# A change to a kernel

A Trainium2 kernel in Tile. Each change is traced through the code before it is run; then its result is given, and at the end why.

## The inputs

From the reference program:

~~~python
D_MODEL = 1024
BATCH = 1
SEQ = 1024
DEPTH = 1
CHUNK = 64
N_META = 16
Q_BLOCK = 128
D_MIX = D_MODEL
FOX_HEADS = 8
FOX_HEAD_DIM = 64
FOX_WIDTH = FOX_HEADS * FOX_HEAD_DIM
HG_HEADS = 4
HG_EXPAND = 128
HG_HEAD_V = (D_MIX - FOX_WIDTH) // HG_HEADS
HG_K = HG_HEADS * HG_EXPAND
HG_V = HG_HEADS * HG_HEAD_V
D_FF = -(-8 * D_MODEL // (3 * 256)) * 256
EPS = 1e-6
MASK_VALUE = -1e30
LOG_F_MIN = -30.0
IN_SIZES = (FOX_WIDTH, FOX_WIDTH, FOX_WIDTH, FOX_HEADS, HG_K, HG_K, HG_V, HG_V)
IN_COLS = sum(IN_SIZES)
kernel_name = "hymba_fox_hgrn2_hybrid_trunk"
_drawn_inputs = setup_inputs
def setup_inputs(seed: int = 0) -> dict:
    key = jax.random.key(seed)
    ks = jax.random.split(key, 14)
    nrm = lambda k, shape, s: jax.random.normal(k, shape, jnp.float32) * s
    return {
        "x": nrm(ks[0], (BATCH, SEQ, D_MODEL), 1.0),
        "meta": nrm(ks[1], (N_META, D_MODEL), 1.0),
        "norm_mix_w": 1.0 + nrm(ks[2], (DEPTH, D_MODEL), 0.02),
        "w_in": nrm(ks[3], (DEPTH, D_MODEL, IN_COLS), D_MODEL ** -0.5),
        "fox_f_bias": 2.0 + nrm(ks[4], (DEPTH, FOX_HEADS), 0.5),
        "hgrn_lb_raw": nrm(ks[5], (DEPTH, HG_K), 1.0),
        "hgrn_norm_w": 1.0 + nrm(ks[6], (DEPTH, HG_HEAD_V), 0.02),
        "w_out": nrm(ks[7], (DEPTH, D_MIX, D_MODEL), D_MIX ** -0.5),
        "norm_ffn_w": 1.0 + nrm(ks[8], (DEPTH, D_MODEL), 0.02),
        "w_ffn_gate": nrm(ks[9], (DEPTH, D_MODEL, D_FF), D_MODEL ** -0.5),
        "w_ffn_up": nrm(ks[10], (DEPTH, D_MODEL, D_FF), D_MODEL ** -0.5),
        "w_ffn_down": nrm(ks[11], (DEPTH, D_FF, D_MODEL), D_FF ** -0.5),
        "norm_final_w": 1.0 + nrm(ks[12], (D_MODEL,), 0.02),
    }
def setup_inputs(seed=0):
    import zlib
    import numpy as np
    out = dict(_drawn_inputs(seed))
    spreads = {}
    factors = {'meta': 3.198,
     'norm_mix_w': 3.728,
     'hgrn_norm_w': 6.38,
     'norm_ffn_w': 12.284,
     'norm_final_w': 8.34}
    for name, (base, spread) in spreads.items():
        noise = np.random.default_rng([zlib.crc32(name.encode()), seed]).standard_normal(out[name].shape)
        drawn = base * np.exp(spread * noise) if base else spread * noise
        out[name] = __import__('jax').numpy.asarray(drawn.astype(out[name].dtype))
    for name, factor in factors.items():
        out[name] = (out[name] * factor).astype(out[name].dtype)
    return out
~~~

## The kernel

This version passes the check below.

~~~python
from contextlib import ExitStack
import concourse.bass as bass
import concourse.tile as tile
from concourse import mybir
from concourse._compat import with_exitstack
from concourse.masks import make_identity
F32 = mybir.dt.float32
F32R = mybir.dt.float32r
I32 = mybir.dt.int32
AF = mybir.ActivationFunctionType
ALU = mybir.AluOpType
AX = mybir.AxisListType
PSUM = bass.MemoryType.PSUM
DRAM = bass.MemoryType.DRAM
P = 128
D = 1024
KT = D // P
META = 16
SEQ = 1024
L = META + SEQ
NT = SEQ // P
HEADS = 8
HD = 64
HGH = 4
DFF = 2816
FT = DFF // P
EPS = 1e-6
BIG = 1e30
ECLAMP = 2.0 ** 60
HF_MIN = -41.0
DIRECT = 0
ORDER = (0, 1, 4, 2, 5, 3, 6, 7)
XJ = 0
WO1 = (4, 5, 6, 7)
WO2 = (0, 1, 2, 3)
WTAGS = ("w_st", "w_st", "w_hi", "w_lo")
WARM = 12
LOG_F_MIN = -30.0
C_FQ, C_FK, C_FV, C_FF, C_HQ, C_HF, C_HI, C_HG = 0, 512, 1024, 1536, 1544, 2056, 2568, 3080
def f32(ap):
    return ap.bitcast(F32)
@with_exitstack
def hybrid_trunk(
    ctx: ExitStack,
    tc: tile.TileContext,
    x: bass.AP,
    meta: bass.AP,
    norm_mix_w: bass.AP,
    w_in: bass.AP,
    fox_f_bias: bass.AP,
    hgrn_lb_raw: bass.AP,
    hgrn_norm_w: bass.AP,
    w_out: bass.AP,
    norm_ffn_w: bass.AP,
    w_ffn_gate: bass.AP,
    w_ffn_up: bass.AP,
    w_ffn_down: bass.AP,
    norm_final_w: bass.AP,
    out: bass.AP,
):
    nc = tc.nc
    vec, act, pool, pe, sync = nc.vector, nc.scalar, nc.gpsimd, nc.tensor, nc.sync
    act.preload_act_table_set("natural_log_exp_and_others")
    dram = ctx.enter_context(tc.tile_pool(name="dram", bufs=1, space=DRAM))
    v_dram = dram.tile([NT + 1, P, HEADS, P], F32, name="v_dram")
    hv_dram = dram.tile([NT + 1, P, HGH * P], F32, name="hv_dram")
    nl_dram = dram.tile([HEADS, L], F32, name="nl_dram")
    mix_dram = dram.tile([KT, P, SEQ], F32, name="mix_dram")
    QN = ("A11", "A12", "A22", "S1", "S2", "S3", "S4")
    h_q = {n: [dram.tile([2, P, 512], F32, name=f"{n}_{d}") for d in range((FT // 2 + 1) // 2)] for n in QN}
    h_dram = dram.tile([NT, P, D], F32, name="h_dram")
    left = lambda name, bufs=1: tc.tile_pool(name=name, bufs=bufs, side="left")
    right = lambda name, bufs=1: tc.tile_pool(name=name, bufs=bufs, side="right")
    w2h_pool, norm_pool = right("w2h"), right("norm", 2)
    w2h, npool = w2h_pool.__enter__(), norm_pool.__enter__()
    xm = npool.tile([P, D], F32, name="xt", tag="xt", bufs=3)
    sync.dma_start(out=xm[:META], in_=meta)
    wb = npool.tile([P, D], F32, name="wb", bufs=1)
    sync.dma_start(out=wb, in_=norm_mix_w[0, :].partition_broadcast(P))
    const = ctx.enter_context(left("const"))
    ident = const.tile([P, P], F32, name="ident")
    make_identity(nc, ident)
    zero = const.tile([P, P], F32, name="zero")
    pool.memset(zero, 0.0)
    small = ctx.enter_context(left("small", 4))
    def rstd(ss, n, rows, width):
        v = small.tile([P, 8], F32, name="rs_v", tag="rs_v")[:rows, :width]
        y = small.tile([P, 8], F32, name="rs_y", tag="rs_y")[:rows, :width]
        t = small.tile([P, 8], F32, name="rs_t", tag="rs_t")[:rows, :width]
        vec.tensor_scalar(v, ss, 1.0 / n, EPS, ALU.mult, ALU.add)
        act.activation(y, v, AF.Ln)
        act.activation(y, y, AF.Exp, scale=-0.5)
        vec.tensor_mul(t, y, y)
        vec.tensor_mul(t, t, v)
        vec.tensor_scalar(t, t, -0.5, 1.5, ALU.mult, ALU.add)
        vec.tensor_mul(y, y, t)
        return y
    w1 = ctx.enter_context(left("w1", 2))
    uT_pool = left("uT")
    uT = uT_pool.__enter__()
    u = (uT.tile([P, KT, L], F32R, name="u_hi"), uT.tile([P, KT, L], F32R, name="u_lo"))
    psg = ctx.enter_context(tc.tile_pool(name="psg", bufs=2, space=PSUM))
    ps_pool = tc.tile_pool(name="ps", bufs=2, space=PSUM)
    ps = ps_pool.__enter__()
    def bank(tag, bufs=None):
        return (psg if tag in ("g", "o") else ps).tile([P, 512], F32, name=tag, tag=tag, **({"bufs": bufs} if bufs else {}))
    dense = lambda: bank("dense", 3)
    hold = []
    def later(ins):
        for h_ in hold:
            after(ins, h_)
        return ins
    def split(hi, lo, src, engine=None):
        later(act.copy(hi, src))
        return later((engine or vec).tensor_sub(lo, src, f32(hi)))
    def norm_transpose(u, xt, rows, wb, xn_pool, col):
        xn = xn_pool.tile([P, D], F32, name="xn", tag="xn")
        junk = xn
        ss = small.tile([P, 1], F32, name="ss", tag="ss")
        act.activation(junk[:rows], xt[:rows], AF.Square, accum_out=ss[:rows])
        r = rstd(ss[:rows], D, rows, 1)
        vec.scalar_tensor_tensor(xn[:rows], xt[:rows], r, wb[:rows], ALU.mult, ALU.mult)
        for g in range(2):
            pt = bank("tr")
            p3 = pt.rearrange("p (k t) -> p k t", t=P)
            for k in range(4):
                pe.transpose(p3[:, k, :rows], xn[:rows, (4 * g + k) * P:(4 * g + k + 1) * P], ident[:rows, :rows])
            hi = u[0][:, 4 * g:4 * g + 4, col:col + rows]
            act.copy(hi, p3[:, :, :rows])
            vec.tensor_sub(u[1][:, 4 * g:4 * g + 4, col:col + rows], p3[:, :, :rows], f32(hi))
    def load_m(c0, wsrc, engine=None):
        st = w1.tile([P, KT, P], F32, name="w_st", tag="w_st")
        sync.dma_start(out=st, in_=wsrc.rearrange("(k p) c -> p k c", p=P)[:, :, c0:c0 + P])
        hi = w1.tile([P, KT, P], F32R, name="w_hi", tag="w_hi")
        lo = w1.tile([P, KT, P], F32R, name="w_lo", tag="w_lo")
        split(hi, lo, st, engine)
        return hi, lo
    def after(ins, other):
        tc.add_manual_dep(ins.ins, other.ins.name,
                          mybir.DependencyInfo(mybir.DependencyClass.NoSync, mybir.DependencyReason.DATA), reason="order")
    def mm3(o, ah, al, bh, bl, first=True, last=True, skip=False):
        pe.matmul(o, lhsT=ah, rhs=bh, start=first, stop=False, skip_group_check=skip)
        pe.matmul(o, lhsT=ah, rhs=bl, start=False, stop=False, skip_group_check=skip)
        pe.matmul(o, lhsT=al, rhs=bh, start=False, stop=last, skip_group_check=skip)
    def form1(u, w, c0, n):
        o = dense()
        hi, lo = w
        for k in range(KT):
            mm3(o[:, :n], hi[:, k, :], lo[:, k, :], u[0][:, k, c0:c0 + n], u[1][:, k, c0:c0 + n], k == 0, k == KT - 1)
        return o[:, :n]
    FULL = ((0, 348), (348, 346), (694, 346))
    REAL = ((META, 512), (META + 512, 512))
    def load_w2(pool_, c0, n, name, tags=("w_st",) * 4, between=None):
        res = []
        for j in range(4):
            st = w1.tile([P, 2, n], F32, name="w_st", tag=tags[j])
            sync.dma_start(out=st, in_=w_in[0, j * 256:(j + 1) * 256, c0:c0 + n].rearrange("(k p) c -> p k c", p=P))
            hi = pool_.tile([P, 2, n], F32R, name=f"{name}h{j}", bufs=1)
            lo = pool_.tile([P, 2, n], F32R, name=f"{name}l{j}", bufs=1)
            if between:
                between(j)
            split(hi, lo, st)
            res.append((hi, lo))
        return res
    def form2(w, col, c0, n, rows=P):
        o = dense()
        for k in range(KT):
            wh, wl = w[k // 2]
            mm3(o[:rows, :n], u[0][:, k, col:col + rows], u[1][:, k, col:col + rows],
                wh[:, k % 2, c0:c0 + n], wl[:, k % 2, c0:c0 + n], k == 0, k == KT - 1)
        return o
    TILES = [(NT, META, 0)] + [(t, P, META + t * P) for t in range(NT)]
    with ExitStack() as norm_ctx:
        norm_ctx.callback(w2h_pool.__exit__, None, None, None)
        norm_ctx.callback(norm_pool.__exit__, None, None, None)
        whi = None
        def hi_tile(slot, rows, col):
            o = form2(whi, col, 0, 512, rows)
            hvt = npool.tile([P, HGH * P], F32, name="hvt", tag="hvt")
            act.copy(hvt[:rows], o[:rows])
            sync.dma_start(out=hv_dram[slot, :rows], in_=hvt[:rows])
        xts = {0: xm}
        def load_x(i):
            xts[i] = npool.tile([P, D], F32, name="xt", tag="xt", bufs=3)
            sync.dma_start(out=xts[i], in_=x[0, TILES[i][0] * P:(TILES[i][0] + 1) * P, :])
        for i, (slot, rows, col) in enumerate(TILES):
            if i == 0:
                wu = bank("o", 1)
                for _ in range(WARM):
                    pe.matmul(wu[:, :P], lhsT=zero, rhs=zero, start=True, stop=True)
                whi = load_w2(w2h, C_HI, 512, "whi", WTAGS, lambda j: load_x(1) if j == XJ else None)
            else:
                if i not in xts:
                    load_x(i)
            xt = xts[i]
            norm_transpose(u, xt, rows, wb, npool, col)
            if i:
                hi_tile(*TILES[i - 1])
        hi_tile(*TILES[-1])
    fbias = const.tile([P, HEADS], F32, name="fbias")
    sync.dma_start(out=fbias, in_=fox_f_bias[0, :].partition_broadcast(P))
    lbraw = const.tile([P, HGH], F32, name="lbraw")
    sync.dma_start(out=lbraw, in_=hgrn_lb_raw[0, :].rearrange("(h p) -> p h", p=P))
    hnw = const.tile([P, 1], F32, name="hnw")
    sync.dma_start(out=hnw, in_=hgrn_norm_w[0, :].rearrange("(p o) -> p o", o=1))
    lbe = const.tile([P, HGH], F32, name="lbe")
    vec.tensor_sub(lbe, lbraw, lbraw)
    act.activation(lbe, lbe, AF.Exp)
    lbs = const.tile([P, HGH], F32, name="lbs")
    vec.reciprocal(lbs, lbe)
    vec.tensor_mul(lbs, lbs, lbe)
    lb = const.tile([P, HGH], F32, name="lb")
    vec.tensor_sub(lb, lbs, lbs)
    omlb = const.tile([P, HGH], F32, name="omlb")
    vec.tensor_scalar(omlb, lb, -1.0, 1.0, ALU.mult, ALU.add)
    lnomlb = const.tile([P, HGH], F32, name="lnomlb")
    act.activation(lnomlb, omlb, AF.Ln)
    fv_pool = left("fv", 2)
    fv = fv_pool.__enter__()
    hg_pool = right("hg", 2)
    hg = hg_pool.__enter__()
    def keep(t, pattern, base, cm):
        pool.affine_select(out=t, in_=t, pattern=pattern, compare_op=ALU.is_ge, fill=0.0, base=base, channel_multiplier=cm)
    mbase = hg.tile([P, P], F32, name="mbase", bufs=1)
    pool.memset(mbase, 1.0)
    mb3 = mbase.rearrange("p (a b) -> p a b", b=4)
    keep(mb3, [[4, 32], [1, 4]], 0, -1)
    keep(mb3, [[-4, 32], [0, 4]], 0, 1)
    mlev = {}
    for lev in (4, 8, 16):
        m = hg.tile([P, 256], F32, name=f"mlev{lev}", bufs=1)
        pool.memset(m, 1.0)
        m4 = m.rearrange("p (c a b) -> p c a b", c=4, b=lev)
        keep(m4, [[0, 4], [-2 * lev, 64 // lev], [0, lev]], 0, 1)
        keep(m4, [[0, 4], [2 * lev, 64 // lev], [0, lev]], lev - 1, -1)
        mlev[lev] = m.bitcast(I32).rearrange("p (a b) -> p a b", b=lev)
    reset4 = hg.tile([P, 512], F32, name="reset4", bufs=1)
    pool.memset(reset4, 1.0)
    pool.memset(reset4.rearrange("p (a b) -> p a b", b=4)[:, :, 0:1], 0.0)
    def fox_v(wv, z, tiles):
        for slot, rows, col in tiles:
            oa = form2(wv, col, 0, 256, rows)
            ob = form2(wv, col, 256, 264, rows)
            vt = fv.tile([P, HEADS, P], F32R, name="vt", tag="vt")
            for g, o in ((0, oa), (1, ob)):
                src = o[:rows, 0:256].rearrange("p (h d) -> p h d", d=HD)
                act.copy(vt[:rows, 4 * g:4 * g + 4, 0:HD], src)
                vec.tensor_sub(vt[:rows, 4 * g:4 * g + 4, HD:P], src, f32(vt[:rows, 4 * g:4 * g + 4, 0:HD]))
            sync.dma_start(out=v_dram[slot, :rows], in_=f32(vt[:rows]))
            vec.tensor_add(z[:rows, slot, :], ob[:rows, 256:264], fbias[:rows])
    def fox_gates(z):
        az = fv.tile([P, NT + 1, HEADS], F32, name="az", bufs=1)
        act.activation(az, z, AF.Abs)
        act.activation(az, az, AF.Exp, scale=-1.0)
        act.activation(az, az, AF.Ln, bias=1.0)
        vec.tensor_scalar(z, z, 0.0, None, ALU.min)
        vec.tensor_sub(z, z, az)
        nlT = fv.tile([HEADS, L], F32, name="nlT", tag="vt")
        for (dst, slots) in ((0, (NT,)), (META, (0, 1, 2, 3)), (META + 512, (4, 5, 6, 7))):
            pt = bank("tr")
            rows = META if slots[0] == NT else P
            for j, s in enumerate(slots):
                pe.transpose(pt[:HEADS, j * P:j * P + rows], z[:rows, s, :], ident[:rows, :rows])
            act.copy(nlT[:, dst:dst + rows * len(slots)], pt[:HEADS, :rows * len(slots)])
        resetg = fv.tile([HEADS, L], F32, name="resetg", tag="vt")
        pool.memset(resetg, 1.0)
        for g in range(1, 4):
            pool.memset(resetg[:, META + 256 * g:META + 256 * g + 1], 0.0)
        vec.tensor_tensor_scan(nlT, resetg, nlT, 0.0, ALU.mult, ALU.add)
        sync.dma_start(out=nl_dram, in_=nlT)
    def hgrn_proj(h):
        g = hg.tile([P, L], F32, name="hg_g", tag="hg_g")
        nk = hg.tile([P, L], F32, name="hg_n", tag="hg_n")
        w = load_m(C_HF + h * P, w_in[0])
        for c0, n in FULL:
            o = form1(u, w, c0, n)
            xs = hg.tile([P, 512], F32, name="gx", tag="gx", bufs=1)[:, :n]
            e = hg.tile([P, 512], F32, name="ge", tag="ge")[:, :n]
            l = hg.tile([P, 512], F32, name="gs", tag="gs")[:, :n]
            gc = g[:, c0:c0 + n]
            vec.tensor_scalar(xs, o, HF_MIN, None, ALU.max)
            act.activation(e, xs, AF.Exp, scale=-1.0)
            act.activation(l, e, AF.Ln, bias=1.0)
            act.activation(gc, e, AF.Ln, bias=1.0, scale=lb[:, h:h + 1])
            vec.tensor_sub(gc, gc, l)
            vec.tensor_scalar(gc, gc, LOG_F_MIN, None, ALU.max)
            vec.scalar_tensor_tensor(nk[:, c0:c0 + n], xs, lnomlb[:, h:h + 1], l, ALU.subtract, ALU.add)
        qs, sgs = [], []
        for (c, sc, tag, lst) in ((C_HQ, float(P) ** -0.5, "hg_q", qs), (C_HG, 1.0, "hg_s", sgs)):
            w = load_m(c + h * P, w_in[0])
            for c0, n in REAL:
                o = form1(u, w, c0, n)
                e = hg.tile([P, 512], F32, name="ge", tag="ge")
                s = hg.tile([P, 512], F32, name="gs", tag="gs")
                act.activation(e, o, AF.Exp, scale=-1.0)
                pool.tensor_scalar(e, e, ECLAMP, 0.0, ALU.min, ALU.max)
                act.activation(s, e, AF.Ln, bias=1.0)
                act.activation(s, s, AF.Exp, scale=-1.0)
                q = hg.tile([P, 512], F32, name=tag, tag=tag)
                vec.scalar_tensor_tensor(q, o, sc, s, ALU.mult, ALU.mult)
                lst.append(q)
        return g, nk, qs, sgs
    def hgrn_compute(h, g, nk, qs, sgs):
        hv = hg.tile([P, NT + 1, P], F32, name="hv", tag="hv", bufs=1)
        sync.dma_start(out=hv[:, :NT, :], in_=hv_dram[:NT, :, h * P:(h + 1) * P].rearrange("t p c -> p t c"))
        sync.dma_start(out=hv[:META, NT, :], in_=hv_dram[NT, :META, h * P:(h + 1) * P])
        pm = hg.tile([P, META], F32, name="pm", tag="pm")
        vec.tensor_tensor_scan(pm, reset4[:, 1:2].to_broadcast([P, META]), g[:, :META], 0.0, ALU.mult, ALU.add)
        kdm = hg.tile([P, META], F32, name="kdm", tag="kdm")
        vec.tensor_add(kdm, pm, nk[:, :META])
        act.activation(kdm, kdm, AF.Exp, scale=-1.0, bias=pm[:, META - 1:META])
        pt = bank("tr")
        pe.transpose(pt[:META, :P], kdm, ident)
        kdmT = hg.tile([META, P], F32, name="kdmT", tag="kdmT", bufs=1)
        act.copy(kdmT, pt[:META, :P])
        pt = bank("tr")
        pe.matmul(pt[:, :P], lhsT=kdmT, rhs=hv[:META, NT, :], start=True, stop=True)
        S = hg.tile([P, P], F32, name="S", tag="S", bufs=3)
        act.copy(S, pt[:, :P])
        for un in range(2):
            col = META + 512 * un
            gu, nu, q = g[:, col:col + 512], nk[:, col:col + 512], qs[un]
            AT = hg.tile([P, 4, P], F32, name="AT", tag="AT")
            pool.memset(AT, 0.0)
            Pt = hg.tile([P, 512], F32, name="hP", tag="hP")
            vec.tensor_tensor_scan(Pt, reset4, gu, 0.0, ALU.mult, ALU.add)
            R = hg.tile([P, 512], F32, name="hR", tag="hR")
            E = hg.tile([P, 512], F32, name="hE", tag="hE")
            X = hg.tile([P, 512], F32, name="hX", tag="hX", bufs=3)
            Y = hg.tile([P, 512], F32, name="hY", tag="hY", bufs=1)
            P3 = Pt.rearrange("p (a b) -> p a b", b=4)
            E3 = E.rearrange("p (a b) -> p a b", b=4)
            R3 = R.rearrange("p (a b) -> p a b", b=4)
            vec.tensor_sub(E3, P3, P3[:, :, 1:2].to_broadcast([P, 128, 4]))
            vec.tensor_add(R, nu, E)
            act.activation(X, E, AF.Exp)
            act.activation(Y, R, AF.Exp, scale=-1.0)
            vec.tensor_sub(R3, R3, E3[:, :, 3:4].to_broadcast([P, 128, 4]))
            vec.tensor_mul(X, X, q)
            gb = bank("g")
            for c in range(4):
                pe.matmul(gb[:, c * P:(c + 1) * P], lhsT=Y[:, c * P:(c + 1) * P], rhs=X[:, c * P:(c + 1) * P], start=True, stop=True)
            vec.copy_predicated(AT, mbase.bitcast(I32).unsqueeze(1).to_broadcast([P, 4, P]), gb.rearrange("p (c t) -> p c t", t=P))
            def gram(lev, X, late):
                gb = bank("g")
                for c in range(4):
                    if lev >= 32:
                        m = pe.matmul(gb[:64, c * 64:(c + 1) * 64], lhsT=X[:, c * 64:(c + 1) * 64],
                                      rhs=X[:, 256 + c * 64:256 + (c + 1) * 64], start=True, stop=True)
                    else:
                        r = X[:, c * P:(c + 1) * P].rearrange("p (a s b) -> p a s b", s=2, b=lev)[:, :, 1, :]
                        m = pe.matmul(gb[:, c * 64:(c + 1) * 64], lhsT=X[:, c * P:(c + 1) * P], rhs=r, start=True, stop=True)
                    if c == 0:
                        after(m, late)
                g3 = gb[:, :256].rearrange("p (c t) -> p c t", t=64)
                if lev <= 16:
                    a = AT.rearrange("p c (a s b) -> p (c a) s b", s=2, b=lev)[:, :, 1, :]
                    vec.copy_predicated(a, mlev[lev], gb[:, :256].rearrange("p (a b) -> p a b", b=lev))
                elif lev == 32:
                    act.copy(AT[0:32, :, 32:64], g3[0:32, :, 0:32])
                    act.copy(AT[64:96, :, 96:128], g3[32:64, :, 32:64])
                else:
                    act.copy(AT[0:64, :, 64:128], g3[0:64, :, :])
            pending = None
            for lev in (4, 8, 16, 32, 64):
                nb = 256 // lev
                P4 = Pt.rearrange("p (a s b) -> p a s b", s=2, b=lev)
                R4 = R.rearrange("p (a s b) -> p a s b", s=2, b=lev)
                q4 = q.rearrange("p (a s b) -> p a s b", s=2, b=lev)
                X = hg.tile([P, 512], F32, name="hX", tag="hX", bufs=3)
                X4 = X.rearrange("p (s a b) -> p a s b" if lev >= 32 else "p (a s b) -> p a s b", s=2, b=lev)
                act.activation(X4[:, :, 0, :], R4[:, :, 0, :], AF.Exp, scale=-1.0)
                act.activation(X4[:, :, 1, :], P4[:, :, 1, :], AF.Exp)
                vec.tensor_sub(R4[:, :, 0, :], R4[:, :, 0, :], P4[:, :, 1, lev - 1:lev].to_broadcast([P, nb, lev]))
                vec.tensor_add(P4[:, :, 1, :], P4[:, :, 1, :], P4[:, :, 0, lev - 1:lev].to_broadcast([P, nb, lev]))
                late = vec.tensor_mul(X4[:, :, 1, :], X4[:, :, 1, :], q4[:, :, 1, :])
                if pending is not None:
                    gram(*pending, late)
                pending = (lev, X)
            kd = hg.tile([P, 512], F32, name="hX", tag="hX", bufs=3)
            act.activation(kd, R, AF.Exp, scale=-1.0)
            act.activation(Pt, Pt, AF.Exp)
            qd = hg.tile([P, 512], F32, name="hY", tag="hY", bufs=1)
            late = vec.tensor_mul(qd, Pt, q)
            gram(*pending, late)
            pt = bank("tr")
            for c in range(4):
                pe.transpose(pt[:, c * P:(c + 1) * P], kd[:, c * P:(c + 1) * P], ident)
            kdT = hg.tile([P, 512], F32, name="hE", tag="hE")
            act.copy(kdT, pt)
            sb = bank("tr")
            for c in range(4):
                pe.matmul(sb[:, c * P:(c + 1) * P], lhsT=kdT[:, c * P:(c + 1) * P], rhs=hv[:, 4 * un + c, :], start=True, stop=True)
            ob = bank("o", 1)
            for c in range(4):
                oc = ob[:, c * P:(c + 1) * P]
                pe.matmul(oc, lhsT=AT[:, c, :], rhs=hv[:, 4 * un + c, :], start=True, stop=False)
                pe.matmul(oc, lhsT=qd[:, c * P:(c + 1) * P], rhs=S, start=False, stop=True)
                Sn = hg.tile([P, P], F32, name="S", tag="S", bufs=3)
                vec.scalar_tensor_tensor(Sn, S, Pt[:, c * P + P - 1:c * P + P], sb[:, c * P:(c + 1) * P], ALU.mult, ALU.add)
                S = Sn
            y = hg.tile([P, 512], F32, name="hE", tag="hE")
            ss = small.tile([P, 4], F32, name="oss", tag="oss")
            for c in range(4):
                act.activation(y[:, c * P:(c + 1) * P], ob[:, c * P:(c + 1) * P], AF.Square, accum_out=ss[:, c:c + 1])
            r = rstd(ss, P, P, 4)
            for c in range(4):
                act.activation(y[:, c * P:(c + 1) * P], ob[:, c * P:(c + 1) * P], AF.Copy, scale=r[:, c:c + 1])
            pt = bank("tr")
            for c in range(4):
                pe.transpose(pt[:, c * P:(c + 1) * P], y[:, c * P:(c + 1) * P], ident)
            zt = hg.tile([P, 512], F32, name="hX", tag="hX", bufs=3)
            vec.scalar_tensor_tensor(zt, pt, hnw[:, 0:1], sgs[un], ALU.mult, ALU.mult)
            sync.dma_start(out=mix_dram[4 + h, :, 512 * un:512 * un + 512], in_=zt)
    def fox_proj(p, fxk):
        KS = [fxk.tile([P, L], F32R, name=f"KS{j}", tag=f"KS{j}") for j in range(2)]
        QA = [fxk.tile([P, SEQ], F32R, name=f"QA{j}", tag=f"QA{j}") for j in range(2)]
        wk, wq = (load_m(c + p * P, w_in[0], pool if p else None) for c in (C_FK, C_FQ))
        lanes = [(0, slice(0, 64), slice(64, 128)), (1, slice(64, 128), slice(0, 64))]
        def keys(i):
            c0, n = FULL[i]
            o = form1(u, wk, c0, n)
            for j, a, b in lanes:
                act.copy(KS[j][a, c0:c0 + n], o[a])
                vec.tensor_sub(KS[j][b, c0:c0 + n], o[a], f32(KS[j][a, c0:c0 + n]))
        def queries(i):
            c0, n = REAL[i]
            o = form1(u, wq, c0, n)
            q = slice(c0 - META, c0 - META + n)
            for j, a, b in lanes:
                act.activation(QA[j][a, q], o[a], AF.Copy, scale=-0.125)
                vec.scalar_tensor_tensor(QA[j][b, q], o[a], -0.125, f32(QA[j][a, q]), ALU.mult, ALU.subtract)
        keys(0)
        queries(0)
        rest = ((lambda: keys(1)), (lambda: (keys(2), queries(1))))
        return KS, QA, rest
    def fox_head_load(p, j):
        h = 2 * p + j
        vt = fx.tile([P, NT + 1, P], F32R, name=f"v{j}", tag=f"v{j}", bufs=1)
        sync.dma_start(out=f32(vt[:, :NT, :]), in_=v_dram[:NT, :, h, :].rearrange("t p c -> p t c"))
        pool.memset(f32(vt[0:48, NT, :]), 0.0)
        for r0 in (0, 32):
            sync.dma_start(out=f32(vt[r0:r0 + META, NT, :]), in_=v_dram[NT, :META, h, :])
        nl = fx.tile([P, L], F32, name=f"nl{j}", tag=f"nl{j}", bufs=1)
        sync.dma_start(out=nl, in_=nl_dram[h, :].partition_broadcast(P))
        tg = fx.tile([P, 4], F32, name=f"tg{j}", tag=f"tg{j}", bufs=2)
        vec.tensor_scalar(tg[:, 0:4], nl[:, META + 255::256], -1.0, None, ALU.mult)
        return vt, nl, tg
    CHUNKS = {144: (256,), 272: (272,), 400: (400,), 528: (264, 264), 656: (328, 328), 784: (392, 392), 912: (456, 456), 1040: (348, 346, 346)}
    def fox_group(p, j, g, KS, QA, vt, nl, tg, mixp):
        QB = fx.tile([P, 256], F32R, name="QB", tag="QB")
        qc = 256 * g
        sync.dma_start(out=f32(QB[0:64]), in_=f32(QA[64:128, qc:qc + 256]))
        sync.dma_start(out=f32(QB[64:128]), in_=f32(QA[0:64, qc:qc + 256]))
        rs = small.tile([P, 2], F32, name="rs", tag="rs")
        Ss = []
        for ii in range(2):
            i = 2 * g + ii
            n = META + P * (i + 1)
            dm = fx.tile([P, P], F32, name="dm", tag="dm")
            pool.affine_select(out=dm, in_=nl[:, n - P:n], pattern=[[-1, P]], compare_op=ALU.is_ge, fill=BIG, base=0, channel_multiplier=1)
            S = fx.tile([P, L], F32, name="S_", tag="S_", bufs=4)
            mx = small.tile([P, 4], F32, name="mx", tag="mx")
            c0, prev, m = 0, 3e38, 0
            for w in CHUNKS[n]:
                sc = bank("g")
                pe.matmul(sc[:, :w], lhsT=QA[:, P * i:P * (i + 1)], rhs=KS[:, c0:c0 + w], start=True, stop=False)
                pe.matmul(sc[:, :w], lhsT=QB[:, P * ii:P * (ii + 1)], rhs=KS[:, c0:c0 + w], start=False, stop=True)
                e = min(c0 + w, n - P)
                for a, b, bias in ((c0, e, nl[:, c0:e]), (n - P, n, dm)):
                    if b > c0 + w:
                        continue
                    vec.tensor_tensor_reduce(out=S[:, a:b], in0=sc[:, a - c0:b - c0], in1=bias, scale=1.0, scalar=prev,
                                             op0=ALU.add, op1=ALU.min, accum_out=mx[:, m:m + 1])
                    prev = mx[:, m:m + 1]
                    m += 1
                c0 += w
            act.activation(S[:, :n], S[:, :n], AF.Exp, scale=-1.0, bias=prev, accum_out=rs[:, ii:ii + 1])
            Ss.append(S)
        rr = small.tile([P, 2], F32, name="rr", tag="rr")
        vec.reciprocal(rr, rs)
        ob = bank("o", 1)
        def pv_meta():
            pt = bank("tr")
            for ii in range(2):
                pe.transpose(pt[:META, ii * P:(ii + 1) * P], Ss[ii][:, 0:META], ident)
            m = mzs[(j + g) % 2]
            act.copy(m[0:META], pt[:META, :256])
            return ((NT, m, 48),), vec.tensor_sub(m[32:48], pt[:META, :256], f32(m[0:META]))
        def pv_pair(b):
            pt = bank("tr")
            blks = ((256, 2 * b), (0, 2 * b + 1))
            for o, blk in blks:
                for ii in range(2):
                    if blk <= 2 * g + ii:
                        c = META + blk * P
                        pe.transpose(pt[:, o + ii * P:o + (ii + 1) * P], Ss[ii][:, c:c + P], ident)
            if b < g:
                hi = fx.tile([P, 512], F32R, name="PH", tag="PH", bufs=3)
                lo = fx.tile([P, 512], F32R, name="PL", tag="PL", bufs=3)
                s0 = 0
            else:
                hi, lo = dzs[(j + g) % 2]
                s0 = P
            act.copy(hi[:, s0:], pt[:, s0:])
            last = vec.tensor_sub(lo[:, s0:], pt[:, s0:], f32(hi[:, s0:]))
            return [(blk, t[:, o:o + 256], P) for o, blk in blks for t in (hi, lo)], last
        def pv_mm(parts, _, late):
            for i, (blk, r, rows) in enumerate(parts):
                m = pe.matmul(ob[:, :256], lhsT=vt[:rows, blk, :], rhs=r, start=blk == NT, stop=blk == 2 * g + 1 and i == 3)
                if i == 0 and late is not None:
                    after(m, late)
        pend = pv_meta()
        for b in range(g + 1):
            nxt = pv_pair(b)
            pv_mm(*pend, nxt[-1])
            pend = nxt
        pv_mm(*pend, None)
        rb = bank("tr")
        for ii in range(2):
            pe.transpose(rb[:HD, ii * P:(ii + 1) * P], rr[:, ii:ii + 1].to_broadcast([P, HD]), ident)
        t = fx.tile([HD, 256], F32, name="ot", tag="ot", bufs=1)
        act.copy(t, ob[HD:P, :256])
        vec.tensor_add(t, t, ob[0:HD, :256])
        vec.tensor_mul(mixp[j * HD:(j + 1) * HD], t, rb[:HD, :256])
        if g < 3:
            w = META + 256 * (g + 1)
            pool.tensor_scalar(nl[:, :w], nl[:, :w], 1.0, tg[:, g:g + 1], ALU.mult, ALU.add)
    def fox_compute(p, KS, QA, rest, extra=None):
        heads = [fox_head_load(p, j) for j in range(2)]
        for g in range(4):
            mixp = fx.tile([P, 256], F32, name="mixp", tag="mixp")
            for j in range(2):
                fox_group(p, j, g, KS[j], QA[j], *heads[j], mixp)
            sync.dma_start(out=mix_dram[p, :, 256 * g:256 * (g + 1)], in_=mixp)
            if g < 2:
                rest[g]()
            if extra:
                extra(g)
    a = hgrn_proj(0)
    wv = load_w2(fv, C_FV, 520, "wv")
    z = fv.tile([P, NT + 1, HEADS], F32, name="z", bufs=1)
    vec.memset(z[:, NT, :], 0.0)
    for s in range(3):
        hgrn_compute(s, *a)
        a = hgrn_proj(s + 1)
        fox_v(wv, z, TILES[3 * s:3 * s + 3])
    fox_gates(z)
    fv_pool.__exit__(None, None, None)
    fxk0_pool = left("fxk0")
    fxk0 = fxk0_pool.__enter__()
    hgrn_compute(3, *a)
    b = fox_proj(0, fxk0)
    hg_pool.__exit__(None, None, None)
    fx_pool, fxk1_pool = right("fx", 2), right("fxk1")
    fx, fxk1 = fx_pool.__enter__(), fxk1_pool.__enter__()
    mzs = [fx.tile([48, 256], F32R, name=f"mz{i}", bufs=1) for i in range(2)]
    dzs = [[fx.tile([P, 512], F32R, name=f"dz{n_}{i}", bufs=1) for n_ in "hl"] for i in range(2)]
    for t in mzs:
        pool.memset(f32(t), 0.0)
    for t in dzs[0] + dzs[1]:
        pool.memset(f32(t[:, 0:P]), 0.0)
    for s in range(3):
        if s:
            b = fox_proj(s, (fxk0, fxk1)[s % 2])
        fox_compute(s, *b)
    fxk0_pool.__exit__(None, None, None)
    b = fox_proj(3, fxk1)
    op_pool, wo_pool = left("op", 2), left("wo")
    wos, op, wo = {}, None, None
    def load_wo(ks):
        for k in ks:
            st = w1.tile([P, D], F32, name="w_st", tag="w_st")
            sync.dma_start(out=st, in_=w_out[0, k * P:(k + 1) * P, :])
            hi = wo.tile([P, D], F32R, name=f"woh{k}")
            lo = wo.tile([P, D], F32R, name=f"wol{k}")
            split(hi, lo, st)
            wos[k] = (hi, lo)
    def after_group(g):
        nonlocal op, wo
        if g == 1:
            uT_pool.__exit__(None, None, None)
            op, wo = op_pool.__enter__(), wo_pool.__enter__()
        load_wo(((), WO1, WO2, ())[g])
    fox_compute(3, *b, after_group)
    fxk1_pool.__exit__(None, None, None)
    fx_pool.__exit__(None, None, None)
    blocks = {}
    def block(pool_, name):
        blocks[name] = (pool_.tile([P, 4, 512], F32R, name=f"{name}_hi"), pool_.tile([P, 4, 512], F32R, name=f"{name}_lo"))
    def put(name, t, src):
        c = slice(t * P, (t + 1) * P)
        return split(blocks[name][0][:, :, c], blocks[name][1][:, :, c], src)
    u2a_pool = right("u2a")
    u2a = u2a_pool.__enter__()
    for name in ("B11", "B21", "B22", "T2", "T3"):
        block(u2a, name)
    wb2 = op.tile([P, D], F32, name="wb2", bufs=1)
    sync.dma_start(out=wb2, in_=norm_ffn_w[0, :].partition_broadcast(P))
    def out_proj(t):
        ts_ = slice(t * P, (t + 1) * P)
        mt = op.tile([P, KT, P], F32, name="mt", tag="mt", bufs=1)
        mh = op.tile([P, KT, P], F32R, name="mh", tag="mh", bufs=1)
        ml = op.tile([P, KT, P], F32R, name="ml", tag="ml", bufs=1)
        for a, b in ((4, 8), (0, 3), (3, 4)):
            sync.dma_start(out=mt[:, a:b, :], in_=mix_dram[a:b, :, ts_].rearrange("k p c -> p k c"))
            split(mh[:, a:b, :], ml[:, a:b, :], mt[:, a:b, :])
        ht = op.tile([P, D], F32, name="ht", tag="ht")
        sync.dma_start(out=ht, in_=x[0, ts_, :])
        os_ = (dense(), dense())
        order = (4, 5, 6, 7, 0, 1, 2, 3)
        for ks in (order[:7], order[7:]):
            for half in range(2):
                hs = slice(512 * half, 512 * half + 512)
                for k in ks:
                    mm3(os_[half], mh[:, k, :], ml[:, k, :], wos[k][0][:, hs], wos[k][1][:, hs], k == 4, k == 3)
        for half in range(2):
            hs = slice(512 * half, 512 * half + 512)
            vec.tensor_add(ht[:, hs], ht[:, hs], os_[half])
        sync.dma_start(out=h_dram[t], in_=ht)
        return ht
    def norm2(t, ht=None):
        return norm2_rest(norm2_first(t, ht))
    def norm2_first(t, ht=None, keep_psum=False):
        if ht is None:
            ht = op.tile([P, D], F32, name="h2", tag="h2")
            sync.dma_start(out=ht, in_=h_dram[t])
        s = op.tile([P, KT, P], F32, name="sT", tag="ml" if t == 7 else "sT", bufs=1)
        junk = s.rearrange("p k c -> p (k c)")
        ss = small.tile([P, 2], F32, name="ss2", tag="ss2")
        for half in range(2):
            hs = slice(512 * half, 512 * half + 512)
            act.activation(junk[:, hs], ht[:, hs], AF.Square, accum_out=ss[:, half:half + 1])
        vec.tensor_add(ss[:, 0:1], ss[:, 0:1], ss[:, 1:2])
        r = rstd(ss[:, 0:1], D, P, 1)
        xn = op.tile([P, D], F32, name="xn", tag="h2")
        for hs in (slice(0, 512), slice(512, 1024)):
            last = vec.scalar_tensor_tensor(xn[:, hs], ht[:, hs], r, wb2[:, hs], ALU.mult, ALU.mult)
        return xn, s, keep_psum, last
    def norm2_rest(first):
        xn, s, keep_psum, _ = first
        pts = []
        for g in range(2):
            pt = bank("tr")
            for k in range(4):
                pe.transpose(pt[:, k * P:(k + 1) * P], xn[:, (4 * g + k) * P:(4 * g + k + 1) * P], ident)
            pts.append(pt.rearrange("p (k t) -> p k t", t=P))
            if not keep_psum:
                act.copy(s[:, 4 * g:4 * g + 4, :], pts[-1])
        return (s, pts) if keep_psum else s
    def pair(t, s1, ta, pts=None):
        c = slice(t * P, (t + 1) * P)
        b11, b21 = ([f32(b[:, :, c]) for b in blocks[n]] for n in ("B11", "B21"))
        b12, b22 = s1[:, :4, :], s1[:, 4:, :]
        t1, t2 = ta[:, :4, :], ta[:, 4:, :]
        sub = pool.tensor_sub if pts is None else vec.tensor_sub
        p12, p22 = (b12, b22) if pts is None else pts
        sub(t1, p12, b11[0])
        sub(t1, t1, b11[1])
        if pts is not None:
            act.copy(b22, p22)
        sub(t2, p22, t1)
        put("T2", t, t2)
        sub(b12, b22, p12)
        done = put("T3", t, b12)
        put("B22", t, b22)
        sub(t2, t2, b21[0])
        sub(t2, t2, b21[1])
        return done
    def ffn_src(wsrc, m):
        return wsrc[0].rearrange("(k p) c -> p k c", p=P)[:, :, m * P:(m + 1) * P]
    def ffn_raw(m):
        sts = []
        for wsrc in (w_ffn_gate, w_ffn_up):
            st = w1.tile([P, KT, P], F32, name="w_st", tag="w_st")
            sync.dma_start(out=st, in_=ffn_src(wsrc, m))
            sts.append(st)
        return sts
    def gate_parts(hi, lo):
        return [[(hi[:, k, :], lo[:, k, :]) for k in range(j, j + 4)] for j in (0, 4)]
    def ffn_load(m):
        sts = ffn_raw(m)
        hi, lo = [w1.tile([P, KT, P], F32R, name=n_, tag=n_) for n_ in ("w_hi", "w_lo")]
        split(hi, lo, sts[0])
        return gate_parts(hi, lo), sts
    def ffn_sums(sts):
        A11, A12, A21, A22 = (t[:, j:j + 4, :].rearrange("p k c -> p (k c)") for t in sts for j in (0, 4))
        S1, S2, S3, S4 = (fw.tile([P, 512], F32, name="sS", tag="sS", bufs=4) for _ in range(4))
        vec.tensor_add(S1, A21, A22)
        vec.tensor_sub(S2, S1, A11)
        vec.tensor_sub(S3, A11, A21)
        vec.tensor_sub(S4, A12, S2)
        parts = [[fw.tile([P, 512], F32R, name=n_, tag=n_, bufs=5) for n_ in ("bh", "bl")] for _ in range(5)]
        return parts, (S2, S3, S1, S4, A22)
    def ffn_splits(sums, which):
        for i in which:
            split(*sums[0][i], sums[1][i])
    def ffn_parts(gate, sums):
        return gate + [[(h_[:, k * P:(k + 1) * P], l_[:, k * P:(k + 1) * P]) for k in range(4)] for h_, l_ in sums[0]]
    def ffn_prep(m):
        gate, sts = ffn_load(m)
        sums = ffn_sums(sts)
        ffn_splits(sums, range(5))
        return ffn_parts(gate, sums)
    def product(o, a, name, cont=False):
        bh, bl = blocks[name]
        for k in range(4):
            mm3(o, a[k][0], a[k][1], bh[:, k, :], bl[:, k, :], not cont and k == 0, k == 3, cont)
    def first_product(a):
        c11 = bank("g")
        product(c11, a, "B11")
        p1 = fw.tile([P, 512], F32, name="p1", tag="p1", bufs=2)
        act.copy(p1, c11)
        return c11, p1
    tas = [None] * 4
    hts = {ORDER[0]: out_proj(ORDER[0])}
    for i, t in enumerate(ORDER):
        if i < NT - 1:
            hts[ORDER[i + 1]] = out_proj(ORDER[i + 1])
        else:
            wo_pool.__exit__(None, None, None)
        if t < 4:
            s_ = norm2(t, hts[t] if i >= DIRECT else None)
            put("B11", t, s_[:, :4, :])
            put("B21", t, s_[:, 4:, :])
            continue
        p_, tag = ((w1, "w_hi"), (w1, "w_lo"), (op, "mt"), (op, "mh"))[t - 4]
        tas[t - 4] = p_.tile([P, KT, P], F32, name=f"ta{t}", tag=tag, **({"bufs": 1} if p_ is op else {}))
        if t < 6:
            s_, pts_, = norm2_rest(norm2_first(t, hts[t], True))
            pair(t - 4, s_, tas[t - 4], pts_)
    s6 = norm2(6, hts[6])
    u2b_pool, fw_pool = right("u2b"), right("fw", 2)
    u2b, fw = u2b_pool.__enter__(), fw_pool.__enter__()
    for name in ("T1", "T4"):
        block(u2b, name)
    loaded = ffn_load(0)
    n7 = norm2_first(7, hts[7], True)
    spare = [op.tile([P, KT, P], F32R, name=n_, tag=n_) for n_ in ("h2", "ht")]
    raw1 = ffn_raw(1)
    split(*spare, raw1[0])
    gates = [loaded[0], gate_parts(*spare)]
    sums = [ffn_sums(loaded[1])]
    ffn_splits(sums[0], (4,))
    firsts = [first_product(g_[0]) for g_ in gates]
    product(firsts[0][0], gates[0][1], "B21", True)
    hold.append(n7[-1])
    s7, p7s = norm2_rest(n7)
    product(firsts[1][0], gates[1][1], "B21", True)
    pair(2, s6, tas[2])
    t3 = pair(3, s7, tas[3], p7s)
    ffn_splits(sums[0], range(4))
    sums.append(ffn_sums(raw1))
    ffn_splits(sums[1], range(5))
    hold.append(t3)
    for j, name in ((0, "T1"), (4, "T4")):
        for t in range(4):
            put(name, t, tas[t][:, j:j + 4, :])
    hold.clear()
    op_pool.__exit__(None, None, None)
    ps_pool.__exit__(None, None, None)
    ps2 = ctx.enter_context(tc.tile_pool(name="ps2", bufs=5, space=PSUM))
    fw2 = ctx.enter_context(left("fw2", 2))
    def bank2():
        return ps2.tile([P, 512], F32, name="pb", tag="pb")
    def tmp(tag):
        return fw2.tile([P, 512], F32, name=tag, tag=tag)
    def gate_up(ms, preps, c11=None, p1=None):
        n = range(len(ms))
        A11, A12, S2, S3, S1, S4, A22 = zip(*preps)
        u3, c22, g0 = ([tmp(t) for i in n] for t in ("u3", "c22", "g0"))
        if c11 is None:
            c11, p1 = zip(*(first_product(a) for a in A11))
        for i in n:
            p6 = bank2()
            product(p6, S2[i], "T2")
            vec.tensor_add(p1[i], p1[i], p6)
            if len(ms) == 1:
                product(c11[0], A12[0], "B21", True)
        for i in n:
            p7 = bank2()
            product(p7, S3[i], "T3")
            vec.tensor_add(u3[i], p1[i], p7)
        c12 = [bank2() for i in n]
        for i in n:
            product(c12[i], S1[i], "T1")
            vec.tensor_add(c22[i], u3[i], c12[i])
        for i in n:
            p4 = bank2()
            product(p4, A22[i], "T4")
            vec.tensor_sub(u3[i], u3[i], p4)
        for i in n:
            product(c12[i], S4[i], "B22", True)
            vec.tensor_add(p1[i], p1[i], c12[i])
            act.activation(g0[i], c11[i], AF.Silu)
            vec.tensor_mul(g0[i], g0[i], u3[i])
            act.activation(p1[i], p1[i], AF.Silu)
            vec.tensor_mul(p1[i], p1[i], c22[i])
            h_sums(ms[i], g0[i], p1[i], u3[i], c22[i])
    even = []
    def h_store(name, i, t):
        sync.dma_start(out=h_q[name][i // 2][i % 2], in_=t)
    def h_sums(m, h0, h1, s1, s2):
        i = m // 2
        if m % 2 == 0:
            even[:] = (h0, h1, s2)
            vec.tensor_sub(s1, h0, h1)
            h_store("A11", i, h0)
            h_store("S3", i, s1)
            return
        g0_, p1_, s4 = even
        vec.tensor_add(s1, p1_, h1)
        vec.tensor_sub(s2, s1, g0_)
        vec.tensor_sub(s4, h0, s2)
        for name, t in (("A12", h0), ("A22", h1), ("S1", s1), ("S2", s2), ("S4", s4)):
            h_store(name, i, t)
    gate_up((0, 1), [ffn_parts(*a) for a in zip(gates, sums)], *zip(*firsts))
    for m in range(2, FT):
        gate_up((m,), (ffn_prep(m),))
    tc.keep_in_program_order(act.preload_act_table_set("natural_log_exp_and_others"))
    ND = (FT // 2 + 1) // 2
    DN = [2] * (ND - 1) + [FT // 2 - 2 * (ND - 1)]
    w_q = w_ffn_down[0].rearrange("(i r p) c -> r p i c", r=2, p=P)
    slots = {}
    def w_load(t, n, d):
        r, c = int(n[1]) - 1, int(n[2]) - 1
        sync.dma_start(out=t, in_=w_q[r, :, 2 * d:2 * d + DN[d], 512 * c:512 * c + 512])
    def where(d, pool_):
        return (dk, "x") if d in (2, ND - 1) else (pool_, "")
    def stage_a(n, d):
        c = DN[d]
        st = fw2.tile([P, c, 512], F32, name="h_st", tag="h_st")
        sync.dma_start(out=st, in_=h_q[n][d][:c].rearrange("i p c -> p i c"))
        pool_, x_ = where(d, fw2)
        hi = pool_.tile([P, c, 512], F32R, name="h_hi", tag="h_hi" + x_)
        lo = pool_.tile([P, c, 512], F32R, name="h_lo", tag="h_lo" + x_)
        split(hi, lo, st)
        return hi, lo
    def stage_b(n, d):
        c = DN[d]
        st = slots.get((n, d))
        if st is None:
            st = w1.tile([P, c, 512], F32, name="w_st", tag="w_st")
            w_load(st, n, d)
        pool_, x_ = where(d, w1)
        hi = pool_.tile([P, c, 512], F32R, name="w_hi", tag="w_hi" + x_)
        lo = pool_.tile([P, c, 512], F32R, name="w_lo", tag="w_lo" + x_)
        split(hi, lo, st)
        return hi, lo
    pa = [bank2(), bank2(), bank2(), bank("g")]
    pb = [bank2(), bank2(), bank("g"), bank("o", 1)]
    PROD = [("A11", "B11", pa), ("A12", "B21", pb), ("S4", "B22", pa), ("S1", "T1", pb),
            ("S2", "T2", pa), ("S3", "T3", pb), ("A22", "T4", pa)]
    items = [(p, d) for p in range(7) for d in range(ND)]
    staged = {}
    def stage(j):
        if j < len(items):
            p, d = items[j]
            staged[j] = (stage_a(PROD[p][0], d), stage_b(PROD[p][1], d))
    def mults(j, ts=range(4)):
        p, d = items[j]
        (ah, al), (bh, bl) = staged[j]
        o = PROD[p][2]
        for k in range(DN[d]):
            for t in ts:
                c = slice(t * P, (t + 1) * P)
                mm3(o[t], ah[:, k, c], al[:, k, c], bh[:, k, :], bl[:, k, :],
                    d == 0 and k == 0, d == ND - 1 and k == DN[d] - 1)
    AHEAD = 2
    for j in range(AHEAD):
        stage(j)
    for p_ in (fw_pool, u2b_pool, u2a_pool):
        p_.__exit__(None, None, None)
    dk = ctx.enter_context(right("dk"))
    def slot(n, d, tag):
        slots[n, d] = dk.tile([P, DN[d], 512], F32, name=f"{n}_{d}", tag=f"{tag}_{d}")
        return slots[n, d]
    def fetch(n, d):
        w_load(slot(n, d, n), n, d)
    def t1(d):
        vec.tensor_sub(slot("T1", d, "T1"), slots["B12", d], slots["B11", d])
    def t2(d):
        slots["T2", d] = slots["B11", d]
        vec.tensor_sub(slots["T2", d], slots["B22", d], slots["T1", d])
    def t3(d):
        slots["T3", d] = slots["B12", d]
        vec.tensor_sub(slots["T3", d], slots["B22", d], slots["B12", d])
    def t4(d):
        slots["T4", d] = slots["B21", d]
        vec.tensor_sub(slots["T4", d], slots["T2", d], slots["B21", d])
    us = [fw2.tile([P, 512], F32, name=f"u_{t}", tag=("u3", "c22")[t % 2]) for t in range(4)]
    rs = [None] * 8
    def rows(t, tag):
        rs[t] = dk.tile([P, D], F32, name=f"r{t}", tag=tag)
        sync.dma_start(out=rs[t], in_=h_dram[t])
    n0, n1 = slice(0, 512), slice(512, 1024)
    def add(o, x, op_=None):
        (op_ or vec.tensor_add)(o, o, x)
    def evac(p, t):
        a, b, r0, r1, u_ = pa[t], pb[t], rs[t], rs[t + 4], us[t]
        if p == 0:
            act.copy(u_, a)
            add(r0[:, n0], a)
        elif p == 1:
            add(r0[:, n0], b)
        elif p == 2:
            add(r0[:, n1], a)
        elif p == 3:
            add(r0[:, n1], b)
            add(r1[:, n1], b)
        elif p == 4:
            add(u_, a)
            add(r0[:, n1], u_)
        elif p == 5:
            add(u_, b)
            add(r1[:, n1], u_)
            add(r1[:, n0], u_)
        else:
            add(r1[:, n0], a, vec.tensor_sub)
    parts = {}
    def final_half(t, n):
        y, ss = parts.get(t) or (dk.tile([P, D], F32, name="y", tag=f"B1{1 + t // 4}_{t % 4}"), small.tile([P, 2], F32, name="ss3", tag="ss3", bufs=8))
        parts[t] = (y, ss)
        i = 0 if n is n0 else 1
        junk = fw2.tile([P, 512], F32, name="junk", tag="g0")
        act.activation(junk, rs[t][:, n], AF.Square, accum_out=ss[:, i:i + 1])
        vec.tensor_mul(y[:, n], rs[t][:, n], wb3[:, n])
    def final(t):
        y, ss = parts[t]
        vec.tensor_add(ss[:, 0:1], ss[:, 0:1], ss[:, 1:2])
        r = rstd(ss[:, 0:1], D, P, 1)
        act.mul(y[:, n0], y[:, n0], r)
        sync.dma_start(out=out[0, t * P:(t + 1) * P, n0], in_=y[:, n0])
        vec.tensor_scalar(y[:, n1], y[:, n1], r, None, ALU.mult)
        sync.dma_start(out=out[0, t * P:(t + 1) * P, n1], in_=y[:, n1])
    work = {}
    def at(j, f, *args):
        work.setdefault(j, []).append((f, args))
    def each(j, f):
        for t in range(4):
            at(j + t, f, t)
    for d in range(ND):
        at(max(d - 2, 0) if d > 1 else 8 + d, fetch, "B11", d)
        at(2 + d, fetch, "B21", d)
        at(8 + d, fetch, "B22", d)
        at(10 + d, fetch, "B12", d)
        at(15 + d, t1, d)
        at(18 + d, t2, d)
        at(24 + d, t3, d)
        at(30 + d, t4, d)
    for p in range(6):
        each(ND * (p + 1), lambda t, p=p: evac(p, t))
    each(3, lambda t: rows(t, f"r{t}"))
    each(22, lambda t: rows(t + 4, f"T1_{t}"))
    each(31, lambda t: final_half(t, n0))
    each(31, lambda t: final_half(t, n1))
    each(32, final)
    each(37, lambda t: final_half(t + 4, n1))
    for j in range(len(items)):
        p, d = items[j]
        stage(j + AHEAD)
        for f, args in work.get(j, ()):
            f(*args)
        if j == 29:
            wb3 = dk.tile([P, D], F32, name="wb3", tag="B11_4")
            sync.dma_start(out=wb3, in_=norm_final_w.partition_broadcast(P))
        if p == 6 and d >= ND - 2:
            if d == ND - 2:
                for t in range(4):
                    for jj in (j, j + 1):
                        if jj not in staged:
                            stage(jj)
                        mults(jj, (t,))
                    evac(6, t)
                    final_half(t + 4, n0)
                    final(t + 4)
            continue
        mults(j)
_INS = ["x", "meta", "norm_mix_w", "w_in", "fox_f_bias", "hgrn_lb_raw", "hgrn_norm_w", "w_out",
        "norm_ffn_w", "w_ffn_gate", "w_ffn_up", "w_ffn_down", "norm_final_w"]
def kernel(**inputs):
    import numpy as _np
    import concourse.bacc as _bacc
    import concourse.tile as _tile
    from concourse.bass_utils import run_bass_kernel_spmd as _run
    nc = _bacc.Bacc("TRN2", target_bir_lowering=False, num_devices=1)
    arrays, args = {}, []
    for name in _INS:
        a = _np.ascontiguousarray(inputs[name])
        arrays[f"in_{name}_dram"] = a
        args.append(nc.dram_tensor(f"in_{name}_dram", a.shape, mybir.dt.from_np(a.dtype), kind="ExternalInput").ap())
    args.append(nc.dram_tensor("out_0_dram", (1, SEQ, D), F32, kind="ExternalOutput").ap())
    with _tile.TileContext(nc) as tc:
        hybrid_trunk(tc, *args)
    r = _run(nc, [arrays], core_ids=[0])
    return r.results[0]["out_0_dram"]
~~~

## The check

Each version is built for the chip and then run in the instruction-level simulator with its race detector on. The run must end, and the outputs must be finite and agree with the reference within bounds. A version can fail by a data race, a semaphore race, a deadlock, NaN or inf, wrong values, a read of memory that it has not written, or a refusal by the build. The simulator fills memory that was never written with NaN and refuses most reads of bytes that still belong to an earlier tile. Tile gives a tile its slot at its first write; tiles of one tag take their slots in the order in which the code first writes them, while other ready work may be reordered; a deadlock over slots is found when the kernel is built.

## Change 1, to the kernel above

~~~diff
--- before.py
+++ after.py
@@ -958,18 +958,18 @@
     each(37, lambda t: final_half(t + 4, n1))
     for j in range(len(items)):
         p, d = items[j]
-        stage(j + AHEAD)
+        if j + AHEAD not in staged:
+            stage(j + AHEAD)
         for f, args in work.get(j, ()):
             f(*args)
         if j == 29:
             wb3 = dk.tile([P, D], F32, name="wb3", tag="B11_4")
             sync.dma_start(out=wb3, in_=norm_final_w.partition_broadcast(P))
-        if p == 6 and d >= ND - 2:
-            if d == ND - 2:
+        if p == 6 and d >= ND - 3:
+            if d == ND - 3:
+                stage(j + 2)
                 for t in range(4):
-                    for jj in (j, j + 1):
-                        if jj not in staged:
-                            stage(jj)
+                    for jj in range(j, j + 3):
                         mults(jj, (t,))
                     evac(6, t)
                     final_half(t + 4, n0)
~~~

### Trace

1. The diff, hunk by hunk.
 - `if j + AHEAD not in staged:` now guards the prefetch. It touches `staged` and the tiles of `stage_a` and `stage_b`.
 - `d >= ND - 3` and `d == ND - 3` move the closing block one item earlier. It touches `pa`, the evacuation, `final_half` and `final`.
 - `stage(j + 2)` is a new unguarded call. It touches tags `h_st`, `h_hix`, `h_lox`, `w_hix`, `w_lox`.
 - `range(j, j + 3)` makes each row group t run three items instead of two.

2. Numbers. `DFF` = 2816, so `FT` = 22, `ND` = 6 and `DN` = [2,2,2,2,2,1]. `items` holds 42 entries, and p = 6 covers j = 36..41. The old block ran at d = 4, j = 40, over items 40 and 41. The new one runs at d = 3, j = 39, over items 39, 40 and 41. At j = 40 and 41 the condition still holds, the inner test fails, and `continue` skips `mults`. Each item is therefore multiplied once per t.

3. Does the guard drop a staging? At j = 0, item 2 is not in `staged`, so it is staged. At j = 20, item 22 is staged. At j = 39, item 41 is staged. At j = 40, `stage(42)` is stopped by `if j < len(items)`. The guard changes nothing.

4. Is item 41 staged twice? Yes: the top of j = 39 stages it, then `stage(j + 2)` stages it again. `where(5, ...)` gives `dk` with the x tags, one slot each. The first copies have only `split`'s write and read as accessors, so they can be released before the second set is written. `staged[41]` then names the second set. Its source `slots["T4", 5]` was written by `t4` at j = 35 and is only read. The duplicate is wasted work that yields the same values; no slot cycle appears.

5. Are three items live together? Item 39 (d = 3) and item 40 (d = 4) take the two slots of `h_hi`, `h_lo`, `w_hi` and `w_lo`, and item 41 uses the x tags. Item 38, the previous x user, had its `mults` issued at j = 38. Nothing allocates a third `h_hi` or `w_hi` before the block's matmuls, so this holds.

6. PSUM: `pa[t]` starts at d = 0 and stops at d = 5, k = 0, which item 41 does before `evac(6, t)`. Each `pa[t]` is a whole bank holding a single accumulation group, so the t-outer order does not mix groups.

7. Is the deferred work scheduled by j finished before a block that now runs at j = 39? `for f, args in work.get(j, ())` precedes the block within one trip.
 - `evac(5, t)`: `each(ND * (p + 1), ...)` with p = 5 gives j = 36..39. All four are issued.
 - `each(32, final)` ends at j = 35.
 - `each(37, lambda t: final_half(t + 4, n1))` gives j = 37, 38, 39, 40. Rows 4, 5 and 6 are in time; `final_half(7, n1)` belongs to j = 40, after the block.

8. Following row 7. At j = 39, t = 3, the block calls `evac(6, 3)`, `final_half(7, n0)` and `final(7)`. `parts.get(7)` is empty, so `final_half(7, n0)` creates `y` (tag `B12_3`) and `ss` (tag `ss3`, eight slots, this being the eighth row's tile). Of these two tiles it writes only `ss[:, 0:1]` and `y[:, n0]`.

9. `final(7)` then issues `vec.tensor_add(ss[:, 0:1], ss[:, 0:1], ss[:, 1:2])`. The only writer of `ss[:, 1:2]` is the `final_half(7, n1)` of j = 40, later in program order. Dependency tracking cannot turn a later write into an earlier one. The column was never written. In addition, `vec.tensor_scalar(y[:, n1], y[:, n1], r, ...)` reads the second half of a slot whose previous tile was `B12`/`T3` for d = 3; its bytes still belong to that tile.

10. Does any line fill these before the read? `rows`, `evac` and `rstd` do not write `y` or `ss[:, 1:2]`. In the old order j = 40's work ran before the block, which closed this; no line closes it now. Rows 4 to 6 stay sound.

11. Weighing. The unwritten read is fixed by program order, so it is met on every schedule. NaN from `ss[:, 1:2]` would follow through `rstd` into row tile 7, but the cause met first is a read of unwritten bytes, with `y[:, n1]` as a second certain read of another tile's data. The double staging is harmless. The forecast is a failure by an uninitialised read, with NaN as the nearest alternative label.

Verdict before the run: it reads memory that it has not written, or goes out of bounds (chance of passing: 2 in 100).

### Result

The version read memory that it had not written, or went out of bounds.

~~~text
RuntimeError: Attempt to read data for sbuf tensor ss3_12706 (id: 1887) accessed memory that's uninitialized
~~~

## Trying a fix

Steps 7 to 9 already found this fault. The message's `ss3_12706` (id 1887) is a tile of tag `ss3`, by those steps that of row 7. `final(7)` reads `ss[:, 1:2]` at j = 39, one trip before `final_half(7, n1)` would write it. Starting that series at 36 puts its last call at 39.

~~~diff
--- before.py
+++ after.py
@@ -956,5 +956,5 @@
     each(31, lambda t: final_half(t, n1))
     each(32, final)
-    each(37, lambda t: final_half(t + 4, n1))
+    each(36, lambda t: final_half(t + 4, n1))
     for j in range(len(items)):
         p, d = items[j]
~~~

All four `final_half(t + 4, n1)` calls now fall at j = 36 to 39, before the block. Each shares its trip with `evac(5, t)`, which is registered earlier and completes `r1[:, n1]`. The `B12_0` to `B12_3` slots last held `T3`, staged by j = 31, and the `ss3` count stays at eight. The remaining risk is the repeated staging of item 41, whose first copies no matmul reads. That is small, so a pass is expected. Chance of passing: 95 in 100.

The patched version passed the check.

The run confirms that moving the series one trip earlier cures the fault. By its diff the patch adds no ordering construct; the patched version was not run on a chip. It gives up nothing of change 1. It does not show that the second `stage(j + 2)` is needed: the call at the top of j = 39 already stages item 41. Calling `final_half(t + 4, n1)` inside the block, before `final(t + 4)`, would be another place to mend.

## Why change 1 failed

The rule that decides the case comes from the code and the check: a VectorE read of a tile needs a write of those bytes of that tile earlier in program order, and dependency tracking only orders a read after writes that precede it there.

Before the change, the block ran at j = 40, and the work list of that trip, with the last `final_half(t + 4, n1)`, came ahead of it. The output on a chip would be wrong too: row tile 7 would get a scale from stale bytes and a second half from unfilled `y[:, n1]`, and `out` is not rewritten afterwards (not run).

The trace in hindsight. Step 7 decided it, by listing j = 37 to 40 against a block at j = 39; steps 8 and 9 followed it to the unwritten column, and these steps hold. The result settles the doubt between an unwritten read and NaN as first failure. The second claimed read, of `y[:, n1]`, was not reached by the failing run; the patched version writes it first too. The double staging of item 41 from steps 4 and 11 stays in the patched version, which supports calling it harmless in the simulator.

To carry over. When a loop's closing block is moved one trip earlier, recheck every call scheduled by trip number that feeds it, especially the last of a staggered series, against the block's new trip and the place of the work list within that trip.
